# A change to a kernel

A Trainium2 kernel in raw Bass. Each change is traced through the code before it is run; then its result is given, and at the end why.

## The inputs

From the reference program:

~~~python
D_MODEL = 1024
BATCH = 1
SEQ = 256
DEPTH = 4
CHUNK = 64
N_MIXERS = 3
HEAD_DIM = 64
N_HEADS = D_MODEL // HEAD_DIM
D_FF = -(-8 * D_MODEL // (3 * 256)) * 256
RMS_EPS = 1e-6
ROPE_THETA = 10000.0
RW_DECAY_LORA = max(32, int(round(1.8 * D_MODEL ** 0.5 / 32)) * 32)
RW_AAA_LORA = max(32, int(round(1.8 * D_MODEL ** 0.5 / 32)) * 32)
RW_MV_LORA = max(32, int(round(1.3 * D_MODEL ** 0.5 / 32)) * 32)
RW_GATE_LORA = max(32, int(round(0.6 * D_MODEL ** 0.8 / 32)) * 32)
RW_GN_EPS = HEAD_DIM * 1e-5
SB_QBLOCK = 128
DS_TOPK_MAX = 256
DS_IDX_HEADS = 8
DS_IDX_DIM = 64
DS_QBLOCK = CHUNK
DS_IN_WIDTH = 3 * D_MODEL + DS_IDX_HEADS * DS_IDX_DIM + DS_IDX_DIM + DS_IDX_HEADS
N_RWKV = (DEPTH + 2) // 3
N_SB = (DEPTH + 1) // 3
N_DSA = DEPTH // 3
DEPTH_2 = 2
GRID_W = 64
CTX_LEN = 256
EPS = 1e-6
N_MOD = 9
D_FF_2 = 2816
CONV_A_W = 256
CONV_A_K = 3
SGU_W = 256
SGU_GROUPS = 4
SGU_GROUP_W = SGU_W // SGU_GROUPS
CHUNK_2 = 128
DA_HEADS = 4
DA_HEAD_DIM = 64
CONF_W = 256
def setup_inputs(seed=0):
    out = dict(first_inputs(seed))
    for name, value in second_inputs(seed + 1).items():
        if name != "x":
            out[name + "_2"] = value
    return out
def setup_inputs(seed=0):
    import zlib
    import numpy as np
    out = dict(_drawn_inputs(seed))
    spreads = {}
    factors = {'norm_mix': 3.098,
     'norm_ffn': 3.861,
     'rw_w1': 8.0,
     'rw_w2': 8.0,
     'rw_a0': 3.478,
     'rw_v0': 8.0,
     'rw_v1': 3.573,
     'rw_v2': 3.525,
     'rw_k_k': 5.325,
     'rw_k_a': 3.224,
     'rw_ln_w': 7.197,
     'rw_ln_b': 7.513,
     'ds_q_norm': 8.0,
     'ds_k_norm': 8.0,
     'norm_g_2': 4.588,
     'sgu_b_2': 56.1,
     'lam_p_2': 3.077,
     'subln_g_2': 200.0,
     'conf_db_2': 64.0,
     'conf_ln_g_2': 200.0,
     'conf_ln_b_2': 200.0,
     'final_g_2': 23.686}
    for name, (base, spread) in spreads.items():
        noise = np.random.default_rng([zlib.crc32(name.encode()), seed]).standard_normal(out[name].shape)
        drawn = base * np.exp(spread * noise) if base else spread * noise
        out[name] = jnp.asarray(drawn.astype(out[name].dtype))
    for name, factor in factors.items():
        out[name] = (out[name] * factor).astype(out[name].dtype)
    return out
~~~

## The kernel

This version passes the check below. Parts that the changes do not touch are left out, as marked.

~~~python
from contextlib import ExitStack, contextmanager
import numpy as np
import concourse.bass as bass
import concourse.mybir as mybir
F32 = mybir.dt.float32
F32R = mybir.dt.float32r
ACT = mybir.ActivationFunctionType
ALU = mybir.AluOpType
AX_X = mybir.AxisListType.X
P = 128
S = 256
TT = S // P
D = 1024
C = D // P
H = 16
DH = 64
# ... lines 17 to 19 left out
CHUNK = 64
NCH = S // CHUNK
L_W, L_A, L_G, L_V = 64, 64, 160, 32
# ... lines 23 to 30 left out
RING = 4
# ... lines 32 to 57 left out
    def after(self, eng, sem, n=1):
        have = self.at(eng, sem) + n
        self.start(eng, sem, have)
        if (sem, name_of(eng)) in self.turns:
            i, per = self.turns[sem, name_of(eng)]
            assert have > 0
            return i * per + have
        return have if have > 0 else None
# ... lines 66 to 88 left out
def dense(name, w, col, n_out, operand, kc=C, tokens_out=False):
# ... lines 90 to 93 left out
    return Projection(name, C, [(w, 0, 0, 1, 0, operand)], by_chunk=True)
def pair(name, w_a, col_a, kc_a, w_b, col_b, kc_b, n_out, operand_a, operand_b):
    return Projection(name, n_out // P, [(w_a, col_a, 0, kc_a, 0, operand_a), (w_b, col_b, 0, kc_b, 1, operand_b)])
def constants():
# ... lines 98 to 100 left out
    parts = {}
# ... lines 102 to 119 left out
    inv = (1.0 / (np.float32(10000.0) ** (np.arange(half, dtype=np.float32) / np.float32(half)))).astype(np.float32)
    ang = (np.arange(S, dtype=np.float32)[None, :] * inv[np.arange(P) % half][:, None]).astype(np.float32)
    parts["cos_head"], parts["sin_head"] = np.cos(ang), np.sin(ang)
    inv = (np.float32(10000.0) ** (-np.arange(nf, dtype=np.float32) / np.float32(nf))).astype(np.float32)
    grid = np.stack([np.arange(S) // 64, np.arange(S) % 64]).astype(np.float32)
    d = np.arange(P) % DA_D
    ang = (grid[d // (2 * nf)] * inv[d % nf][:, None]).astype(np.float32)
    parts["cos_axial"], parts["sin_axial"] = np.cos(ang), np.sin(ang)
# ... lines 128 to 141 stand in the diff
        a = np.asarray(a, np.float32)
        at[name] = (n, a.shape[1])
        cols.append(a)
        n += a.shape[1]
    return np.ascontiguousarray(np.concatenate(cols, axis=1)), at
def vector_rows():
    rows, at, n = [], {}, 0
# ... lines 149 to 151 left out
        at[name] = n
# ... lines 153 to 156 left out
    rows, at, n = [], {}, 0
    for name, k in (("conv_a_w_2", CA_K * D2), ("conf_dw_2", CF_K * D2), ("conf_db_2", D2),
                    ("conf_ln_g_2", D2), ("conf_ln_b_2", D2)):
        at[name] = n
# ... lines 161 to 163 left out
def build(nc, a, out, CONST_AT):
# ... lines 165 to 168 left out
    ADA_GROUPS = N_MOD * D // ADA_N
    ADA_FIRST = ADA_GROUPS - 4 * NCH
    ADA_SETS = 3
    with ExitStack() as ctx:
        place = [-(-nc.sbuf_base // 64) * 64]
        def sb(name, cols, dt=F32, at=None):
            off = place[0] if at is None else at
            t = nc.alloc_sbuf_tensor_at(name, [P, cols], dt, offset=off)
            if at is None:
                place[0] += -(-cols * 4 // 64) * 64
            return t
# ... lines 180 to 190 left out
        CTX = sb("CTX", C * S)
# ... lines 192 to 200 left out
        eps = sb("eps", 3)
        STD = sb("STD", S)
        RSTD = sb("RSTD", S)
        silu = [sb(f"silu{i}", S) for i in range(2)]
        hid = sb("hid", S)
        place[0] += (64 - place[0]) % 256
        w_at = []
        W = []
        for i in range(9):
            w_at.append(place[0])
            W.append(sb(f"W{i}", C * S))
        HH = sb("HH", FC * S, F32R, at=w_at[0])
        HL = sb("HL", FC * S, F32R, at=w_at[0] + FC * S * 4)
        OUTH = sb("OUTH", C * S, F32R, at=w_at[7])
        OUTL = sb("OUTL", C * S, F32R, at=w_at[8])
        SQSUM, SQLAST = (sb(f"sq{k}", S, at=w_at[5] + (C // 2 + k) * S * 4) for k in range(2))
        VF = sb("VF", C * S)
        l_at = place[0]
# ... lines 219 to 224 left out
        bank = [ctx.enter_context(nc.psum_tensor(f"bank{i}", [P, 512], F32)) for i in range(8)]
        def const(name):
            o, n = CONST_AT[name]
            return cst[:, o:o + n]
# ... lines 229 to 234 left out
        after, repeat = counts.after, counts.repeat
# ... lines 236 to 277 left out
        dve_step = sem("dve_step")
# ... lines 279 to 295 left out
        scan_in = sem("scan_in")
        gram_ready = sem("gram_ready")
        turned_ready = sem("turned_ready")
        turned_taken = sem("turned_taken")
        gram_taken = sem("gram_taken")
# ... lines 301 to 307 left out
        sol_taken = sem("sol_taken")
        chunk_out = sem("chunk_out")
        state_ready = sem("state_ready")
        y_taken = sem("y_taken")
        side_done = sem("side_done")
# ... lines 313 to 380 left out
        def plan_ffn(name, w_gate, gate_col, w_up, up_col, w_down, operand=A):
# ... lines 382 to 444 left out
        def steps_of(eng, g, per, step, peel=False, last_straight=False):
            full = g.steps // g.body
            first = 1 if peel or any(counts.at(eng, x) < 0 for x in per) else 0
            last = full - (1 if last_straight else 0)
# ... lines 449 to 474 left out
        def sp_direct(sp, name):
# ... lines 476 to 478 left out
            before = sum(x.n_panels for x in order[:order.index(g)] if not x.direct)
            for rnd in range(ADA_GROUPS):
                if rnd == 1:
                    sp.wait_ge(panels_done, before)
# ... lines 483 to 492 left out
        def sp_panels(sp, name):
# ... lines 494 to 496 left out
            def step(s, j):
                for k in range(g.pps):
                    slot = (g.p0 + j * g.pps + k) % RING
                    if behind_direct and isinstance(s, int) and s * g.pps + k < RING:
                        last = int(order[at - 1].name[3:]) * ADA_GROUPS * RING + RING * (ADA_GROUPS - ADA_SETS)
                        sp.wait_ge(direct_used, last + s * g.pps + k + 1)
# ... lines 503 to 518 left out
        def act_round(act, g, q):
            slot, n = (g.p0 + q) % RING, g.panels[q % g.pps][3] * g.width
            act.wait_ge(raw_landed[slot], after(act, raw_landed[slot], 16))
            act.activation(whi[slot][:, 0:n], raw[slot][:, 0:n], ACT.Copy).then_inc(hi_ready, 1)
        def act_panels(act, name, work=None, by_hand=False, then=None):
# ... lines 524 to 561 left out
        def act_prepare(act, host, s):
# ... lines 563 to 575 left out
            if (host, s) in ROOT_AT:
                act.wait_ge(sums_ready, after(act, sums_ready))
                act.activation(STD[:, :], bank[4][:, 0:S], ACT.Sqrt, bias=eps[:, 0:1], scale=1.0 / D).then_inc(std_ready, 1)
# ... lines 579 to 620 left out
        def act_high_parts(act, name, until):
            f = FFN[name]
            for c in range(high_made[0], until):
# ... lines 624 to 635 left out
                act.activation(AH_v[:, c, 0:S], xc, ACT.Copy, scale=f.gain(c)).then_inc(hi_part, 1)
# ... lines 637 to 757 left out
        def take_copy(dve, dst, scale=None):
            def take(s, j, banks):
                o = dst[:, bass.ds(s * S, S)]
                if scale is None:
                    dve.tensor_copy(o, banks[0][:, 0:S]).then_inc(bank_free, 1)
                else:
                    dve.tensor_scalar(o, banks[0][:, 0:S], scale, None, ALU.mult).then_inc(bank_free, 1)
            return take
        def take_tokens(dve, dst):
            def take(s, j, banks):
                for tt in range(TT):
                    dve.tensor_copy(dst[:, tt, bass.ds(s * S, S)], banks[tt][:, 0:S]).then_inc(bank_free, 1)
            return take
        def take_residual(dve, x, gate=None):
            def take(s, j, banks):
                o = x[:, bass.ds(s * S, S)]
                if gate is None:
                    dve.tensor_tensor(o, o, banks[0][:, 0:S], ALU.add).then_inc(bank_free, 1)
# ... lines 776 to 787 left out
        def act_norm(act, x, h=None, shift=None):
# ... lines 789 to 791 left out
            act.activation(STD[:, :], bank[4][:, 0:S], ACT.Sqrt, bias=eps[:, 0:1], scale=1.0 / D).then_inc(std_ready, 1)
            if h is None:
                return
            for c in range(C):
# ... lines 796 to 799 left out
                else:
                    act.activation(o, i, ACT.Copy).then_inc(hi_part, 1)
# ... lines 802 to 848 left out
        def act_ffn(act, name):
# ... lines 850 to 864 left out
            def gate(s, j, k):
                if k == 0 and isinstance(s, int) and s == 0:
                    act.wait_ge(sums_ready, after(act, sums_ready))
                    act.activation(STD[:, :], bank[4][:, 0:S], ACT.Sqrt, bias=eps[:, 0:1], scale=1.0 / D).then_inc(std_ready, 1)
# ... lines 869 to 888 left out
        def dve_ffn_explicit(dve, name):
            hidden = bank[5][:, 0:S]
            def take(s, j, banks):
                dve.wait_ge(silu_ready, after(dve, silu_ready))
                o = bass.ds(s * S, S)
                dve.tensor_tensor(hidden, silu[j % 2][:, :], banks[1][:, 0:S], ALU.mult).then_inc(bank_free, 2)
# ... lines 895 to 901 left out
        def dve_ffn(dve, name):
# ... lines 903 to 914 left out
            def step(s, j):
                banks = [bank[(g.t0 + j * g.tiles + t) % RING] for t in range(g.tiles)]
# ... lines 917 to 920 left out
                dve.tensor_tensor(bank[6][:, b * S:(b + 1) * S], banks[0][:, 0:S], RSTD[:, :], ALU.mult).then_inc(gate_ready, 1)
# ... lines 922 to 924 left out
                dve.tensor_tensor(up, banks[1][:, 0:S], RSTD[:, :], ALU.mult).then_inc(bank_free, 2)
# ... lines 926 to 954 left out
        def act_inverse_root(act, t):
            act.activation(t, t, ACT.Ln).then_inc(act_step, 1)
            act.wait_ge(act_step, after(act, act_step))
            act.activation(t, t, ACT.Exp, scale=-0.5).then_inc(root_ready, 1)
        offset = sb("offset", 4)
        log_probe = sb("log_probe", 1)
        LAM = sb("LAM", 8)
        RW_H, RW_D, RW_XA, RW_XB, RW_R, RW_K, RW_A, RW_CUM, RW_G = W[0], W[1], W[2], CTX, W[3], W[4], W[6], W[7], W[8]
        RW_T, KEPT = W[8], LAM
        RW_Q, RW_P, RW_B, RW_C, RW_Y, RW_BONUS = W[3], W[0], W[1], W[4], W[6], W[2]
# ... lines 965 to 977 stand in the diff
        ADA_VISITS = (0, 3, 6, 9, 12, 15, 18, 20)
        CENTRE = sb("CENTRE", P, at=a_at)
        CENTRED, SPREAD = bank[0:4], bank[4:8]
        FIRST_TILES = 3
        cond = sb("cond", C * 32)
# ... lines 983 to 986 left out
        def lora_parts(layer):
            parts = [("w", RW_XB, lw1, L_W), ("a", RW_XB, la1, L_A)]
# ... lines 989 to 1024 left out
        def pe_lora_out(pe, part, act_known=False):
            name = part[0]
            banks = lora_banks(name)
# ... lines 1028 to 1059 left out
        def act_lora_out(act, part, j):
            name = part[0]
            dst = {"w": RW_CUM, "a": RW_A, "v": RW_XA, "g": RW_G}[name]
            banks = lora_banks(name)
# ... lines 1064 to 1078 left out
        def act_entry(act, layer):
            if layer:
# ... lines 1081 to 1083 left out
                act.activation(STD[:, :], bank[4][:, 0:S], ACT.Sqrt, bias=eps[:, 0:1], scale=1.0 / D).then_inc(std_ready, 1)
            tile = act_panels(act, f"rw{layer}.r", by_hand=True)
            def high(c):
                act.wait_ge(mixed_ready, after(act, mixed_ready))
                act.activation(AH_v[:, c, 0:S], rw_mixed(c), ACT.Copy).then_inc(hi_part, 1)
            for c in range(C):
# ... lines 1090 to 1092 left out
                act.activation(RW_H[:, c * S:(c + 1) * S], rw_h(c), ACT.Copy).then_inc(h_copied, 1)
# ... lines 1094 to 1153 left out
        def dve_take_r(dve, layer):
            dve.wait_ge(panels_done, after(dve, panels_done, C))
            for b in range(RING):
                dve.tensor_copy(RW_R[:, b * 2 * S:(b + 1) * 2 * S], bank[b][:, :]).then_inc(bank_free, 2)
            dve.wait_ge(bank_free, tiles_of(f"rw{layer}.r"))
        def act_rwkv(act, layer):
            j = layer // 3
            parts = lora_parts(layer)
# ... lines 1162 to 1170 left out
            act.wait_ge(lora_in, after(act, lora_in, len(parts)))
            for c in range(C):
                cs, scale = slice(c * S, (c + 1) * S), vec("rw_k_k", j, c)
# ... lines 1174 to 1180 left out
            act.wait_ge(lora_taken, after(act, lora_taken, 8 * len(parts)) - 8)
# ... lines 1182 to 1190 left out
            act.activation(RW_XB[:, :], RW_CUM[:, :], ACT.Exp, scale=DECAY).then_inc(exp_ready, 1)
            act.wait_ge(exp_ready, after(act, exp_ready))
            act.activation(RW_CUM[:, :], RW_CUM[:, :], ACT.Exp, scale=-DECAY).then_inc(exp_ready, 1)
            act.wait_ge(exp_ready, after(act, exp_ready))
            for s in range(4, C):
                tile(s)
            act_ada_rows(act, bank[0], ADA_FIRST)
# ... lines 1198 to 1207 stand in the diff
                    for h, banks in zip(HALF, INV_BANKS):
                        act.wait_ge(inv_half, after(act, inv_half))
                        o, i = IT[:, h], banks[0][:, h]
                        if lv == 5:
                            o, i = blocks(o, lv, 1), blocks(i, lv, 1)
                        act.activation(o, i, ACT.Copy).then_inc(inv_half_taken, 1)
                    if ch == 1 and lv < 5:
                        if lv == 1:
                            act.wait_ge(bonus_gated, after(act, bonus_gated))
                        for c in (2 * lv - 2, 2 * lv - 1):
                            cs = slice(c * S, (c + 1) * S)
                            op = act.activation(RW_G[:, cs], RW_G[:, cs], ACT.Copy, scale=vec("rw_ln_w", layer // 3, c))
                        if lv == 4:
                            op.then_inc(gate_scaled, 1)
# ... lines 1222 to 1228 stand in the diff
                                   OUT_BANKS[k][:, h].rearrange("p (c t) -> p c t", t=CHUNK),
                                   ACT.Copy).then_inc(y_taken if ch < NCH - 1 else head_in, 1)
                act_ada_place(act, layer // 3, ADA_BANK, ADA_FIRST + 4 * ch, 4)
            out_panels = G[f"rw{layer}.out"]
            pairs = [slice(2 * p * S, 2 * (p + 1) * S) for p in range(4)]
            def squared_pair(p):
                act.wait_ge(centred, after(act, centred))
                act.activation(RW_B[:, pairs[p]], CENTRED[p][:, :], ACT.Square).then_inc(centre_squares, 1)
# ... lines 1237 to 1246 left out
            for p in range(4):
                act.wait_ge(spread_ready, after(act, spread_ready))
                act.activation(SPREAD[p][:, :], SPREAD[p][:, :], ACT.Ln, bias=eps[:, 2:3], scale=1.0 / DH).then_inc(act_step, 1)
            for p in range(4):
                act.wait_ge(act_step, after(act, act_step))
                act.activation(SPREAD[p][:, :], SPREAD[p][:, :], ACT.Exp, scale=-0.5).then_inc(root_ready, 1)
            for p in range(4):
                act.wait_ge(y_gated, after(act, y_gated))
                act.activation(OUTH[:, pairs[p]], SPREAD[p][:, :], ACT.Copy).then_inc(hi_part, 1)
# ... lines 1256 to 1275 left out
        def act_ada_rows(act, ps, groups):
            act.wait_ge(direct_used, after(act, direct_used, RING * groups))
            act.activation(ada_tok[0:32 * groups, :], ps[0:32 * groups, :], ACT.Copy).then_inc(ada_rows, 1)
# ... lines 1279 to 1295 left out
        def pe_scan(pe, layer):
            V = rw_values(layer)
            halves = [[(c, slice(DH * hh, DH * hh + DH)) for c in range(C // 2 * h, C // 2 * (h + 1)) for hh in range(2)]
                      for h in range(2)]
            heads = halves[0] + halves[1]
            visits = [0]
            SIDES = (slice(0, DH), slice(DH, 2 * DH))
            def other(r):
                return SIDES[1 - r.start // DH]
            def fill():
                ch, v = visits[0] // VISITS, visits[0] % VISITS
# ... lines 1307 to 1314 left out
            pe.wait_ge(scan_in, after(pe, scan_in))
            pe.wait_ge(ada_ready, after(pe, ada_ready))
            for ch in range(NCH):
                def tok(t, c, r):
                    return t[r, c * S + ch * CHUNK:c * S + (ch + 1) * CHUNK]
                def sq(t, c, r):
                    return t[r, c * DH:(c + 1) * DH]
                last = ch == NCH - 1
                def straight(o, stat, mov, c):
                    for r in SIDES:
                        mm = pe.matmul(sq(o, c, r), stat(c, r), mov(c, r), start=True, stop=True)
                    return mm
                def crossed(o, stat, mov, c):
                    for r, x in zip(SIDES, SIDES[::-1]):
                        mm = pe.matmul(sq(o, c, x), stat(c, r), mov(c, r), start=True, stop=True)
                    return mm
                def of(t):
# ... lines 1332 to 1355 stand in the diff
                    mm.then_inc(side_done, 1)
# ... lines 1357 to 1381 stand in the diff
                                o, y = blocks(o, lv, 1), blocks(y, lv, 1)
                            mm = pe.matmul(o, sq(LOFF, c, r), y, start=True, stop=True)
                        mm.then_inc(inv_half, 1)
# ... lines 1385 to 1391 stand in the diff
                                           start=True, stop=True)
                            if lv < 5:
                                mm = pe.matmul(blocks(sq(INV_BANKS[h][2], c, r), lv, 0), sq(IT, c, r), blocks(sq(IX, c, r), lv, 0),
                                               start=True, stop=True)
                        mm.then_inc(inv_off, 1)
                pe.wait_ge(rhs_taken, after(pe, rhs_taken))
                for h in range(2):
                    fill()
                    pe.wait_ge(inv_taken, after(pe, inv_taken))
                    for c, r in halves[h]:
# ... lines 1402 to 1432 stand in the diff
        def pe_rwkv(pe, layer):
            parts = lora_parts(layer)
            pe_entry(pe, layer)
            if layer == 0:
                pe_small_tables(pe)
            pe.wait_ge(lora_landed, after(pe, lora_landed, 16 * (9 if layer else 7)))
            pe_lora(pe, parts[0], first=True)
# ... lines 1440 to 1485 left out
        def dve_scan(dve, layer):
            def masked(dst, src, mask):
                return dve.tensor_tensor(dst.rearrange("p (c t) -> p c t", t=DH), src.rearrange("p (c t) -> p c t", t=DH),
                                         const(mask).unsqueeze(1).to_broadcast([P, dst.shape[1] // DH, DH]), ALU.mult)
            def eye_minus(t):
                v = t.rearrange("p (c t) -> p c t", t=DH)
                return dve.scalar_tensor_tensor(v, v, -1.0, const("eye64").unsqueeze(1).to_broadcast([P, C, DH]),
                                                ALU.mult, ALU.add)
            wend = WEND[:, :].rearrange("p (c n) -> p c n", n=NCH)
            for ch in range(NCH):
# ... lines 1496 to 1515 stand in the diff
                        y, dy = blocks(IY[:, h], lv, 1), blocks(banks[1][:, h], lv, 1)
                        last = dve.tensor_tensor(y, y, dy, ALU.subtract)
                        if lv < 5:
                            x, dx = blocks(IX[:, h], lv, 0), blocks(banks[2][:, h], lv, 0)
                            dve.tensor_tensor(x, x, dx, ALU.subtract)
                            last = masked(LOFF[:, h], L_[:, h], f"lower{lv + 1}")
                        last.then_inc(inv_taken, 1)
# ... lines 1523 to 1536 left out
                for k, h in enumerate(HALF):
# ... lines 1538 to 1542 left out
                    if ch:
                        dve.tensor_tensor(STATE[:, h], STATE[:, h], src, ALU.add).then_inc(dve_step, 1)
                        dve.wait_ge(dve_step, after(dve, dve_step))
                        src = STATE[:, h]
                    dve.tensor_tensor(STATE[:, h].rearrange("p (c t) -> p c t", t=DH), src.rearrange("p (c t) -> p c t", t=DH),
                                      wend[:, cs, ch:ch + 1].to_broadcast([P, C // 2, DH]), ALU.mult).then_inc(state_ready, 1)
                    dve.wait_ge(state_ready, after(dve, state_ready))
            dve.wait_ge(head_in, after(dve, head_in, 2))
        def dve_rwkv(dve, layer):
# ... lines 1552 to 1560 left out
            mixed(3, RW_XB).then_inc(lora_in, 1)
# ... lines 1562 to 1569 left out
            mixed(4, RW_XB).then_inc(lora_in, 1)
# ... lines 1571 to 1583 left out
            mixed(5, RW_XB).then_inc(lora_in, 1)
# ... lines 1585 to 1605 left out
            dve.tensor_tensor(RW_K[:, :], t[:, :], RW_K[:, :], ALU.mult).then_inc(dve_step, 1)
# ... lines 1607 to 1626 left out
            dve.wait_ge(bank_free, tiles_of(f"rw{layer}.v"))
            dve_heads(dve, lambda s, ps: dve.tensor_tensor(RW_BONUS[:, s], ps, V[:, s], ALU.mult)).then_inc(bonus_ready, 1)
            dve.wait_ge(lora_mid, after(dve, lora_mid, len(lora_parts(layer)) - 2))
            dve.wait_ge(exp_ready, after(dve, exp_ready))
            dve.wait_ge(exp_ready, after(dve, exp_ready))
            g64 = [x[:, :].rearrange("p (g t) -> p g t", t=CHUNK) for x in (kk, RW_CUM)]
            dve.tensor_tensor(g64[0][:, :, 1:CHUNK], g64[0][:, :, 1:CHUNK], g64[1][:, :, 0:CHUNK - 1], ALU.mult)
            dve.tensor_copy(WEND[:, :].unsqueeze(2), g64[1][:, :, CHUNK - 1:CHUNK])
            dve.tensor_tensor(RW_Q[:, :], RW_R[:, :], RW_CUM[:, :], ALU.mult)
            dve.tensor_tensor(RW_C[:, :], RW_K[:, :], RW_XB[:, :], ALU.mult)
            dve.tensor_tensor(b[:, :], b[:, :], RW_XB[:, :], ALU.mult).then_inc(scan_in, 1)
            dve.wait_ge(scan_in, after(dve, scan_in))
            dve_scan(dve, layer)
            yc = RW_P
            pairs = [slice(2 * p * S, 2 * (p + 1) * S) for p in range(4)]
            dve.wait_ge(gate_scaled, after(dve, gate_scaled))
            for p in range(4):
                dve.wait_ge(centre_squares, after(dve, centre_squares))
                dve.tensor_tensor(yc[:, pairs[p]], CENTRED[p][:, :], RW_G[:, pairs[p]], ALU.mult).then_inc(centred_taken, 1)
# ... lines 1646 to 1649 left out
            for p in range(4):
# ... lines 1651 to 1653 left out
                dve.tensor_tensor(SPREAD[p][:, :], SPREAD[p][:, :], RW_BONUS[:, pairs[p]], ALU.add).then_inc(y_gated, 1)
# ... lines 1655 to 1735 left out
        def act_sb(act):
# ... lines 1737 to 1740 left out
            def softplus(pair_):
# ... lines 1742 to 1744 left out
                for hd in pair_:
                    act.wait_ge(act_step, after(act, act_step))
                    act.activation(SB_SP[hd % 4], SB_SP[hd % 4], ACT.Exp, scale=-1.0).then_inc(act_step, 1)
# ... lines 1748 to 1764 left out
        def dve_sb(dve, layer):
# ... lines 1766 to 1768 left out
            def masked(hd):
                b = hd % 4
                dve.wait_ge(exps_ready, after(dve, exps_ready))
                ps = bank[SB_BANK[b]][:, 0:SB_N]
                dve.scalar_tensor_tensor(SB_SP[b], ps, 0.0, SB_SP[b], ALU.max, ALU.add).then_inc(dve_step, 1)
                dve.wait_ge(dve_step, after(dve, dve_step))
                dve.tensor_tensor(SB_MASKED[b], SB_SP[b], const("earlier"), ALU.mult).then_inc(later_in, 1)
                dve.tensor_tensor(SB_LOG[hd % 8], ps, SB_SP[b], ALU.subtract).then_inc(dve_step, 1)
                dve.wait_ge(dve_step, after(dve, dve_step))
                dve.wait_ge(later_in, after(dve, later_in))
# ... lines 1779 to 1782 left out
            def weights(hd):
                dve.wait_ge(att_raw, after(dve, att_raw))
                o = SB_LOG[hd % 8]
                dve.tensor_tensor(o, o, const("earlier"), ALU.mult).then_inc(att_ready, 1)
# ... lines 1787 to 1831 left out
        def sp_ds_small(sp):
            w = a["ds_w_in"][0]
            for k in range(2):
                sp.dma_start(
                    kiw[:, :].rearrange("p (c m) -> p c m", m=P)[:, :, k * DH:(k + 1) * DH],
                    w[:, DS_COLS:DS_COLS + DH].rearrange("(c p) m -> p c m", p=P)).then_inc(small_landed, 16)
            sp.dma_start(wiw[:, :].rearrange("p (c m) -> p c m", m=IDX_H),
                                         w[:, DS_COLS + DH:DS_COLS + DH + IDX_H].rearrange("(c p) m -> p c m", p=P)).then_inc(small_landed, 16)
        def pe_ds(pe):
# ... lines 1841 to 1852 left out
            def index(hd):
                r, c = head_rows(hd)
                if hd >= 4:
                    pe.wait_ge(idx_taken, after(pe, idx_taken))
                for qt in range(TT):
                    mm = pe.matmul(bank[4 + hd % 4][:, qt * S:(qt + 1) * S],
                                   DS_QI[r, c * S + qt * P:c * S + (qt + 1) * P], DS_QI[r, 4 * S:5 * S],
                                   start=True, stop=True)
                mm.then_inc(idx_ready, 1)
# ... lines 1862 to 1905 left out
            def turn(hd):
# ... lines 1907 to 1931 left out
        def act_ds(act):
# ... lines 1933 to 1940 left out
            def inverse_norms():
                for k in range(4):
                    act.wait_ge(ds_sums, after(act, ds_sums))
                    act.activation(bank[4 + k][:, :], bank[4 + k][:, :], ACT.Ln, bias=eps[:, 0:1],
                                   scale=1.0 / DH).then_inc(act_step, 1)
                for k in range(4):
                    act.wait_ge(act_step, after(act, act_step))
                    act.activation(bank[4 + k][:, :], bank[4 + k][:, :], ACT.Exp, scale=-0.5).then_inc(ds_roots, 1)
            def index(hd):
                act.wait_ge(idx_ready, after(act, idx_ready))
                o = bank[4 + hd % 4][:, :]
                act.activation(o, o, ACT.Relu).then_inc(idx_act, 1)
# ... lines 1953 to 1979 left out
            def turned(hd):
# ... lines 1981 to 1983 left out
                act.activation(DS_PT[hd % 2], bank[6 + hd % 2][:, :], ACT.Copy).then_inc(att_turned_taken, 1)
# ... lines 1985 to 1990 left out
        def dve_ds(dve, layer):
# ... lines 1992 to 2014 left out
            def index(hd):
                dve.wait_ge(idx_act, after(dve, idx_act))
                for qt in range(TT):
                    o = SC[:, qt * S:(qt + 1) * S]
                    op = dve.scalar_tensor_tensor(o, bank[4 + hd % 4][:, qt * S:(qt + 1) * S],
                                                  WI[:, qt * IDX_H + hd:qt * IDX_H + hd + 1], o, ALU.mult, ALU.add)
                op.then_inc(idx_taken, 1)
                dve.wait_ge(idx_taken, after(dve, idx_taken))
# ... lines 2023 to 2055 left out
            dve.tensor_scalar(WI[:, :], bank[5][:, 0:TT * IDX_H], IDX_H ** -0.5 * DH ** -0.5, None, ALU.mult).then_inc(dve_step, 1)
# ... lines 2057 to 2085 left out
            def logits(hd):
# ... lines 2087 to 2091 left out
                dve.scalar_tensor_tensor(l, bank[4 + hd % 2][:, :], DH ** -0.5, SEL, ALU.mult, ALU.add).then_inc(dve_step, 1)
# ... lines 2093 to 2158 left out
        def sp_setup(sp):
            sp.dma_start(cst[:, 0:IDENT], a["const"][:, 0:IDENT]).then_inc(const_landed, 16)
# ... lines 2161 to 2173 left out
        def sp_const_rest(sp):
            sp.dma_start(cst[:, IDENT:], a["const"][:, IDENT:]).then_inc(const_rest_landed, 16)
# ... lines 2176 to 2195 left out
        def pe_small_tables(pe):
# ... lines 2197 to 2199 left out
            pe.transpose(bank[5][:, 2 * NV2:2 * NV2 + 12], ROWS3[0:12, :], const("ident")[0:12, 0:12]).then_inc(vec_turned, 1)
# ... lines 2201 to 2230 left out
        def act_setup(act):
# ... lines 2232 to 2238 left out
            act.activation(X_SUMS, X_SUMS, ACT.Sqrt, bias=eps[:, 0:1], scale=1.0 / D).then_inc(std_ready, 1)
# ... lines 2240 to 2341 left out
        def pe_ffn_turning(pe, name, turn=None):
# ... lines 2343 to 2358 left out
        def dve_ffn_turning(dve, name, l, turn=None):
# ... lines 2360 to 2427 left out
        def pe_diff(pe, s):
            parts = keys_of(s)
# ... lines 2430 to 2440 left out
            def turn(u):
# ... lines 2442 to 2516 left out
        def pe_mix(pe, l, s):
# ... lines 2518 to 2557 left out
            scores, turn, output = pe_diff(pe, s)
            score_at, _, turn_at, output_at, last = unit_steps(s)
# ... lines 2560 to 2586 left out
        def act_mix(act, l, s):
# ... lines 2588 to 2631 left out
            score_at, _, turn_at, output_at, last = unit_steps(s)
# ... lines 2633 to 2669 left out
        def dve_mix(dve, l, s):
# ... lines 2671 to 2836 left out
            score_at, mix_at, _, output_at, last = unit_steps(s)
# ... lines 2838 to 3014 left out
    table, at = constants()
# ... lines 3016 to 3023 left out
~~~

## The check

Each version is built for the chip and then run in the instruction-level simulator with its race detector on. The run must end, and the outputs must be finite and agree with the reference within bounds. A version can fail by a data race, a semaphore race, a deadlock, NaN or inf, wrong values, a read of memory that it has not written, or a refusal by the build. The simulator fills memory that was never written with NaN and refuses most reads of bytes that still belong to an earlier tile. The race detector takes semaphore waits and drains, with what follows from them, as order. Queue order serves between TensorE's matmuls and transposes, except in the row-tile case below; on another engine it does not order a compute instruction's write after an earlier compute instruction's read, whatever the distance. It also counts as data races, when nothing orders them, two engines on one PSUM bank and 32-partition quadrant, reads included; two matmuls from different row tiles of one tiling mode into one bank and quadrant; and two Pool instructions in which different Q7 cores both read or both write the same 16 partitions, the cores being counted from each operand's start partition. A wait on an engine's compute instruction covers its earlier compute instructions. Most reads of SBUF or PSUM bytes last written under another tensor's name are refused, padding included.

## Change 1, to the kernel above

~~~diff
--- before.py
+++ after.py
@@ -128,14 +128,13 @@
     parts["earlier"] = np.concatenate([(st * P + p) < t[:, st * P:] for st in range(TT)], axis=1)
     parts["after"] = p > f
     j, i = np.arange(P)[:, None] % CHUNK, np.arange(CHUNK)[None, :]
-    parts["before"] = j < i
-    parts["upto"] = j <= i
     parts["below"] = j > i
     for lv in range(6):
         b = 2 ** lv
         parts[f"upper{lv}"] = ((j // b) % 2 == 0) & (i // b == j // b + 1)
         parts[f"lower{lv}"] = ((i // b) % 2 == 0) & (j // b == i // b + 1)
     parts["eye64"] = j == i
+    parts["past"] = np.concatenate([j < i, j <= i], axis=1)
     parts["carry"] = np.broadcast_to(t % CHUNK != 0, (P, S))
     at, cols, n = {}, [], 0
     for name, a in parts.items():
@@ -965,13 +964,18 @@
         lora_wa, lora_g, lora_gv = silu[0], silu[1], hid
         WEND = sb("WEND", C * NCH)
         Q4 = 512
-        GBQ, GCP, GCQ = (CTX[:, k * Q4:(k + 1) * Q4] for k in range(3))
-        L_, VT, BT, CT = (W[7][:, k * Q4:(k + 1) * Q4] for k in range(4))
+        GPQ = [CTX[:, k * 2 * Q4:(k + 1) * 2 * Q4].rearrange("p (c k t) -> p c k t", k=2, t=DH) for k in range(2)]
+        PQ = sb("PQ", 4 * C * S, at=w_at[0])[:, :].rearrange("p (w n) -> p w n", w=4)[:, 0:4:3, :]
+        BC = sb("BC", 4 * C * S, at=w_at[1])[:, :].rearrange("p (w n) -> p w n", w=4)
+        BC = [BC[:, 0:4:3, :], BC[:, 3::-3, :]]
         work = [sb(f"scan{k}", Q4, at=l_at + k * Q4 * 4) for k in range(7)]
-        IY, IX, IT, LOFF, RHS, SOL, STATE = (t[:, :] for t in work)
+        IY, IX, IT, LOFF, RHS, TBC1, STATE = (t[:, :] for t in work)
+        L_, VS, TBC = W[7][:, 0:Q4], [W[7][:, k * Q4:(k + 1) * Q4] for k in (1, 2)], [W[7][:, 3 * Q4:4 * Q4], TBC1]
+        PAST = const("past")
         KK_MIN = 1e-24
         HALF = [slice(h * Q4 // 2, (h + 1) * Q4 // 2) for h in range(2)]
-        INV_BANKS = [(bank[0], bank[1], bank[2]), (bank[3], bank[4], bank[6])]
+        INV_BANKS = [(bank[0], bank[3], bank[2]), (bank[1], bank[6], bank[4])]
+        GRAM_BANKS = [(bank[3], bank[2]), (bank[6], bank[4])]
         OUT_BANKS, STATE_BANKS = (bank[5], bank[4]), (bank[2], bank[6])
         ADA_BANK = bank[7]
         VISITS = 1 + 5 * 4 + 4
@@ -1198,10 +1202,13 @@
             act_lora_out(act, parts[-1], j)
             act_ada_place(act, layer // 3, bank[0], 0, ADA_FIRST)
             for ch in range(NCH):
-                for t, b in ((VT, 1), (BT, 1), (CT, 0)):
-                    if ch < NCH - 1 or t is VT:
-                        act.wait_ge(turned_ready, after(act, turned_ready))
-                        act.activation(t, bank[b][:, :], ACT.Copy).then_inc(turned_taken, 1)
+                act.wait_ge(turned_ready, after(act, turned_ready))
+                act.activation(VS[0][DH:P, :], bank[1][DH:P, :], ACT.Copy)
+                act.activation(VS[1][0:DH, :], bank[1][0:DH, :], ACT.Copy).then_inc(turned_taken, 1)
+                if ch < NCH - 1:
+                    act.wait_ge(turned_ready, after(act, turned_ready))
+                    act.activation(TBC[0], bank[1][:, :], ACT.Copy)
+                    act.activation(TBC[1], bank[0][:, :], ACT.Copy).then_inc(turned_taken, 1)
                 act.wait_ge(rhs_ready, after(act, rhs_ready))
                 act.activation(RHS, bank[5][:, :], ACT.Copy).then_inc(rhs_taken, 1)
                 for lv in range(1, 6):
@@ -1222,7 +1229,8 @@
                 act_ada_rows(act, ADA_BANK, 4)
                 for h, banks in zip(HALF, INV_BANKS):
                     act.wait_ge(sol_ready, after(act, sol_ready))
-                    act.activation(SOL[:, h], banks[0][:, h], ACT.Copy, scale=-1.0).then_inc(sol_taken, 1)
+                    for s, r in enumerate((slice(0, DH), slice(DH, P))):
+                        act.activation(VS[s][r, h], banks[0][r, h], ACT.Copy, scale=-1.0).then_inc(sol_taken, 1)
                 for k, h in enumerate(HALF):
                     act.wait_ge(chunk_out, after(act, chunk_out))
                     act.activation(v3(RW_Y)[:, k * C // 2:(k + 1) * C // 2, ch * CHUNK:(ch + 1) * CHUNK],
@@ -1332,24 +1340,24 @@
                     return lambda c, r: tok(t, c, r)
                 def eye(c, r):
                     return const("ident")[r, r]
+                def keys(c, r):
+                    return BC[SIDES.index(r)][r, :, c * S + ch * CHUNK:c * S + (ch + 1) * CHUNK]
+                def queries(c, r):
+                    return PQ[r, :, c * S + ch * CHUNK:c * S + (ch + 1) * CHUNK]
                 for c in range(C):
                     mm = straight(bank[0], of(RW_P), of(RW_B), c)
                     turn = crossed(bank[1], of(V), eye, c)
                 mm.then_inc(gram_ready, 1)
                 turn.then_inc(turned_ready, 1)
-                if ch:
-                    pe.wait_ge(state_ready, after(pe, state_ready))
-                for c in range(C):
-                    straight(bank[3], of(RW_B), of(RW_P), c)
-                    mm = crossed(bank[2], of(RW_C), of(RW_P), c)
-                mm.then_inc(gram_ready, 1)
-                if ch:
-                    pe.wait_ge(state_ready, after(pe, state_ready))
-                    pe.wait_ge(y_taken, after(pe, y_taken, 2))
-                for c in range(C):
-                    straight(bank[6], of(RW_B), of(RW_Q), c)
-                    mm = crossed(bank[4], of(RW_C), of(RW_Q), c)
-                mm.then_inc(gram_ready, 1)
+                for h in range(2):
+                    if ch:
+                        pe.wait_ge(state_ready, after(pe, state_ready))
+                    if ch and h:
+                        pe.wait_ge(y_taken, after(pe, y_taken, 2))
+                    for c, r in halves[h]:
+                        mm = pe.matmul(GRAM_BANKS[h][SIDES.index(r)][:, c % 4 * P:(c % 4 + 1) * P], keys(c, r), queries(c, r),
+                                       start=True, stop=True)
+                    mm.then_inc(gram_ready, 1)
                 if ch:
                     for c, r in heads:
                         mm = pe.matmul(sq(bank[5], c, r), tok(RW_P, c, r), sq(STATE, c, r), start=c == 0, stop=False)
@@ -1357,25 +1365,23 @@
                 pe.wait_ge(turned_taken, after(pe, turned_taken))
                 pe.wait_ge(gram_taken, after(pe, gram_taken))
                 if not last:
-                    for c in range(C):
-                        mm = straight(bank[1], of(RW_B), eye, c)
-                        turn = crossed(bank[0], of(RW_C), eye, c)
+                    for c, r in heads:
+                        mm = pe.matmul(bank[1 - SIDES.index(r)][:, c * DH:(c + 1) * DH], keys(c, r), eye(c, r), start=True, stop=True)
                     mm.then_inc(turned_ready, 1)
-                    turn.then_inc(turned_ready, 1)
                 fill()
                 pe.wait_ge(gram_taken, after(pe, gram_taken, 2))
                 if ch:
                     pe.wait_ge(side_done, after(pe, side_done))
                 for c, r in heads:
-                    x = other(r)
-                    mm = pe.matmul(sq(bank[5], c, r), sq(GCP, c, x), sq(VT, c, x), start=not ch and c == 0, stop=c == C - 1)
+                    x, s = other(r), SIDES.index(r)
+                    mm = pe.matmul(sq(bank[5], c, r), GPQ[s][x, c, 0, :], sq(VS[s], c, x), start=not ch and c == 0, stop=c == C - 1)
                 mm.then_inc(rhs_ready, 1)
                 for lv in range(1, 6):
                     for h in range(2):
                         fill()
                         pe.wait_ge(inv_taken, after(pe, inv_taken))
                         if lv == 1 and h == 0 and not last:
-                            pe.wait_ge(turned_taken, after(pe, turned_taken, 2))
+                            pe.wait_ge(turned_taken, after(pe, turned_taken))
                         for c, r in halves[h]:
                             o, y = sq(INV_BANKS[h][0], c, r), sq(IY, c, r)
                             if lv == 5:
@@ -1385,7 +1391,7 @@
                     for h in range(2):
                         fill()
                         if lv == 1 and h == 1:
-                            pe.wait_ge(gram_taken, after(pe, gram_taken))
+                            pe.wait_ge(gram_taken, after(pe, gram_taken, 2))
                         pe.wait_ge(inv_half_taken, after(pe, inv_half_taken))
                         for c, r in halves[h]:
                             mm = pe.matmul(blocks(sq(INV_BANKS[h][1], c, r), lv, 1), sq(IX, c, r), blocks(sq(IT, c, r), lv, 1),
@@ -1402,31 +1408,25 @@
                         mm = pe.matmul(sq(INV_BANKS[h][0], c, r), sq(IY, c, r), sq(RHS, c, r), start=True, stop=True)
                     mm.then_inc(sol_ready, 1)
                 firsts, lasts = (0, C // 2), (C // 2 - 1, C - 1)
-                for h in range(2):
-                    for c in range(C // 2 * h, C // 2 * (h + 1)):
-                        if not last:
-                            for r in SIDES:
-                                x = other(r)
-                                mm = pe.matmul(sq(STATE_BANKS[h], c, r), sq(CT, c, x), sq(VT, c, x), start=c in firsts, stop=False)
-                        if ch:
-                            for r in SIDES:
-                                mm = pe.matmul(sq(OUT_BANKS[h], c, r), sq(STATE, c, r), tok(RW_Q, c, r), start=c in firsts, stop=False)
-                    mm.then_inc(side_done, 1)
-                for h in range(2):
-                    pe.wait_ge(side_done, after(pe, side_done))
-                    for c, r in halves[h]:
-                        x = other(r)
-                        mm = pe.matmul(sq(OUT_BANKS[h], c, r), sq(VT, c, x), sq(GCQ, c, x), start=not ch and c in firsts, stop=False)
-                    mm.then_inc(side_done, 1)
+                if ch:
+                    for h in range(2):
+                        for c, r in halves[h]:
+                            mm = pe.matmul(sq(OUT_BANKS[h], c, r), sq(STATE, c, r), tok(RW_Q, c, r), start=c in firsts, stop=False)
+                        mm.then_inc(side_done, 1)
                 for h in range(2):
                     fill()
-                    pe.wait_ge(side_done, after(pe, side_done))
-                    pe.wait_ge(sol_taken, after(pe, sol_taken))
+                    if ch:
+                        pe.wait_ge(side_done, after(pe, side_done))
+                    pe.wait_ge(sol_taken, after(pe, sol_taken, 2))
                     for c, r in halves[h]:
-                        mm = pe.matmul(sq(OUT_BANKS[h], c, r), sq(SOL, c, r), sq(GBQ, c, r), start=False, stop=c in lasts)
+                        s = SIDES.index(r)
+                        mm = pe.matmul(sq(OUT_BANKS[h], c, r), VS[s][:, c * DH:(c + 1) * DH], GPQ[s][:, c, 1, :],
+                                       start=not ch and c in firsts, stop=c in lasts)
                     if not last:
                         for c, r in halves[h]:
-                            mm = pe.matmul(sq(STATE_BANKS[h], c, r), sq(BT, c, r), sq(SOL, c, r), start=False, stop=c in lasts)
+                            s = SIDES.index(r)
+                            mm = pe.matmul(sq(STATE_BANKS[h], c, r), TBC[s][:, c * DH:(c + 1) * DH], VS[s][:, c * DH:(c + 1) * DH],
+                                           start=True, stop=True)
                     mm.then_inc(chunk_out, 1)
             assert visits[0] == NCH * VISITS
             pe.wait_ge(ada_ready, after(pe, ada_ready))
@@ -1496,20 +1496,26 @@
                 dve.wait_ge(gram_ready, after(dve, gram_ready))
                 masked(L_, bank[0][:, :], "below")
                 masked(IX, bank[0][:, :], "lower0").then_inc(gram_taken, 1)
-                dve.wait_ge(gram_ready, after(dve, gram_ready))
-                masked(IY, bank[3][:, :], "upper0").then_inc(dve_step, 1)
                 dve.wait_ge(gram_taken, after(dve, gram_taken))
                 eye_minus(IX)
+                for h in range(2):
+                    dve.wait_ge(gram_ready, after(dve, gram_ready))
+                    for s, r in enumerate((slice(0, DH), slice(DH, P))):
+                        g = GRAM_BANKS[h][s][r, :].rearrange("p (c k t) -> p c k t", k=2, t=DH)[:, :, 0, :]
+                        y = IY[r, HALF[h]].rearrange("p (c t) -> p c t", t=DH)
+                        op = dve.tensor_tensor(y, g, const("upper0")[r, :].unsqueeze(1).to_broadcast([DH, C // 2, DH]), ALU.mult)
+                op.then_inc(dve_step, 1)
                 dve.wait_ge(dve_step, after(dve, dve_step))
                 eye_minus(IY)
                 for h in HALF:
                     masked(LOFF[:, h], L_[:, h], "lower1").then_inc(inv_taken, 1)
-                masked(GCP, bank[2][:, :], "before").then_inc(gram_taken, 2)
-                dve.wait_ge(gram_ready, after(dve, gram_ready))
-                masked(GBQ, bank[6][:, :], "upto")
-                masked(GCQ, bank[4][:, :], "upto").then_inc(gram_taken, 1)
+                for h in range(2):
+                    for s in range(2):
+                        g = GRAM_BANKS[h][s][:, :].rearrange("p (c t) -> p c t", t=P)
+                        o = GPQ[s][:, h * C // 2:(h + 1) * C // 2].rearrange("p c k t -> p c (k t)")
+                        dve.tensor_tensor(o, g, PAST.unsqueeze(1).to_broadcast([P, C // 2, P]), ALU.mult).then_inc(gram_taken, 1)
                 dve.wait_ge(inv_taken, after(dve, inv_taken, 2))
-                dve.wait_ge(gram_taken, after(dve, gram_taken, 3))
+                dve.wait_ge(gram_taken, after(dve, gram_taken, 4))
                 for lv in range(1, 6):
                     for h, banks in zip(HALF, INV_BANKS):
                         dve.wait_ge(inv_off, after(dve, inv_off))
~~~

### Trace

1. Inventory, in diff order.
 - `constants`: `before` and `upto` become one 128-column `past`, placed after `eye64`.
 - Names: `GPQ` (CTX, 2 × 1024 columns); `PQ` (new tensor at `w_at[0]`, 4·C·S columns); `BC` (new tensor at `w_at[1]`, same size); `VS` and `TBC` over W[7] and `scan5`; `INV_BANKS` reordered; `GRAM_BANKS` added.
 - ACT: V is turned into halves of `VS`, `TBC` is filled from banks 1 and 0, and solutions go into `VS` (`sol_taken` twice per half).
 - PE: `keys` and `queries`; grams in two halves into banks 3/2 and 6/4; turning of B and C; right side from `GPQ`/`VS`; waits on `turned_taken` and `gram_taken`; output and state as K=128 products.
 - DVE: `IY` by halves and sides; `GPQ` masked in four writes, each raising `gram_taken`.

2. Space and shapes. Each W is C·S·4 = 8192 bytes, so W0..W8 are contiguous at a 64-byte granule. `PQ` spans W0..W3 and its slice `0:4:3` is W0 and W3, that is RW_P and RW_Q. `BC` spans W1..W4, and its slice picks W1 and W4, RW_B and RW_C. Both tensors are placed with `at`, so `place` does not grow. The constants keep the same number of columns. `GPQ` takes 2048 columns of CTX, which has exactly 2048. Extents hold.

3. Do the halves of the K=128 products agree? Side 0 keys are [B, C]: partitions 0..63 of its gram carry B and 64..127 carry C. Side 1 uses `3::-3`, giving [C, B]. `VS[0]` has the solution in rows 0..63 and V in 64..127; `VS[1]` is the reverse. B meets the solution and C meets V on both sides. `TBC[0]` comes from bank 1, which gets side 0 (`1 - SIDES.index(r)`), so that agrees too. Whether the builder takes the negative slice cannot be told from the printed lines; the VectorE requirement of unit steps belongs only to its fast modes and does not bear on a TensorE operand.

4. Row tiles. Side 0 runs in rows 0..63 and writes bank 3 or 6; side 1 runs in rows 64..127 and writes bank 2 or 4. The PSUM page of the Trainium skill says different row tiles may not write one bank and quadrant at the same time. Gram writes and turns are separated by side, so they do not meet. Crossed products in bank 5 use different output quadrants for different sides.

5. Who writes the bytes that `keys` and `queries` read? Among the printed writes before the scan are `dve.tensor_tensor(RW_Q[:, :], RW_R[:, :], RW_CUM[:, :], ALU.mult)`, where RW_Q is W[3], and `dve.tensor_tensor(RW_C[:, :], RW_K[:, :], RW_XB[:, :], ALU.mult)`, where RW_C is W[4]. These write under the names W3 and W4. Nothing printed in this path writes under `PQ` or `BC`; both appear only as views for PE reads. `pe.wait_ge(scan_in, ...)` orders the data in time, but the tensor name differs.

6. Is a second name over the same bytes allowed? The check refuses most reads of bytes last written under another tensor's name. `HH`, `OUTH` and `scan{k}` are other placed tensors; the `scan{k}` views are filled under their own names before reads (`IX` by `masked(IX, ...)`, `RHS` by ACT). `PQ` and `BC` differ: for layer 0, ch 0, h 0, c 0, the matmul takes `BC[0][0:64, :, 0:64]`, bytes last written as W1 and W4, and `PQ[0:64, :, 0:64]`, bytes last written as W0 and W3. The W3 and W4 writes are seen directly. That read is refused, on every schedule.

7. `gram_taken` counts. DVE raises it once after `IX`, then in order h0s0, h0s1, h1s0, h1s1: values 1, 2, 3, 4, 5. PE in ch 0 waits for 1, then `after(pe, gram_taken, 2)` = 3, and at lv 1, h 1 for 5. Totals per chunk are 5 and 5, so there is no drift; DVE waits 1 and 4.

8. Does value 3 suffice for the right side? The matmuls after it run `for c, r in heads`, c = 0..7, reading `GPQ[s][x, c, 0, :]`. Columns of c = 4..7 are written by the DVE writes that raise 4 and 5. The old code had `masked(GCP, ...).then_inc(gram_taken, 2)`, which covered all of it. `turned_taken` is from ACT, and does not cover these writes. What `fill` waits on is partly left out, but nothing printed closes this. So heads 4..7 race with the masking: a second fault, met after the gram matmuls of step 6.

9. Other counts. `turned_taken` per non-last chunk: raised 2, waited 1 + 1. `sol_taken`: raised 2 per half, waited 2. `side_done` for ch > 0: raised 1 + 2, waited 1 + 2; for ch 0 none. `chunk_out`: one per half as before. All balance.

10. Removed order. Off-diagonal level-1 products for h 0 write banks 3 and 2, whose `GPQ` reads ended at value 3; for h 1 they write banks 6 and 4 after value 5. Bank 1 for h 1 and bank 0 for h 0 follow the second `turned_taken`. `eye_minus(IY)` follows `dve_step`, whose increment rides the last `IY` write. `VS` gets new V only after ACT waited for `chunk_out`. Those places hold.

11. Weighing. Two faults stand: the aliased reads through `PQ` and `BC`, certain in the first gram matmul of the first chunk, and the unordered `GPQ` reads of heads 4..7 some instructions later. The first is met first and ends the run as a read of bytes belonging to another tensor. Should the simulator let the aliases through, the race would be the expected report. The forecast is a refused read.

Verdict before the run: it reads memory that it has not written, or goes out of bounds (chance of passing: 4 in 100).

### Result

The version was refused by the build.

~~~text
AssertionError: matmul: the stationary operand (lhsT) lowers to [[8192, 64], [6144, 2], [1, 64]], which must be a [K, M] pattern with exactly one free dimension (got 3 dims including the partition dim); slice or rearrange lhsT so its free dims merge (the compiler back end: "RHS AP can only have one free dimension")
  line 2993, in build: @block.tensor
  line 2996, in _: pe_rwkv(pe, 0)
  line 1466, in pe_rwkv: pe_scan(pe, layer)
  line 1358, in pe_scan: mm = pe.matmul(GRAM_BANKS[h][SIDES.index(r)][:, c % 4 * P:(c % 4 + 1) * P], keys(c, r), queries(c, r),
~~~

## Trying a fix

The message rejects `keys(c, r)` as the stationary operand. `PQ` and `BC` have 4·C·S = 8192 columns, hence the row pitch; blocks 0 and 3 lie 3·2048 = 6144 elements apart, so `[6144, 2], [1, 64]` cannot merge into one free dimension. The line that set it off is the `BC` slice `0:4:3`, used as `lhsT`. The turning matmul hands over the same `keys` and would fail likewise. A repair can use one 64-column run per stationary: B to output partitions `r`, C to `other(r)`, which keeps the stacked layout and all K=128 products. Separate reads through `RW_P`, `RW_Q`, `RW_B` and `RW_C` also remove the foreign-name reads of steps 5 and 6. Reordering the W tensors would reach left-out users. Step 8's unordered `GPQ` reads are mended by waiting for all four masks before the right side.

~~~diff
--- before.py
+++ after.py
@@ -966,7 +966,4 @@
         Q4 = 512
         GPQ = [CTX[:, k * 2 * Q4:(k + 1) * 2 * Q4].rearrange("p (c k t) -> p c k t", k=2, t=DH) for k in range(2)]
-        PQ = sb("PQ", 4 * C * S, at=w_at[0])[:, :].rearrange("p (w n) -> p w n", w=4)[:, 0:4:3, :]
-        BC = sb("BC", 4 * C * S, at=w_at[1])[:, :].rearrange("p (w n) -> p w n", w=4)
-        BC = [BC[:, 0:4:3, :], BC[:, 3::-3, :]]
         work = [sb(f"scan{k}", Q4, at=l_at + k * Q4 * 4) for k in range(7)]
         IY, IX, IT, LOFF, RHS, TBC1, STATE = (t[:, :] for t in work)
@@ -1342,7 +1339,7 @@
                     return const("ident")[r, r]
                 def keys(c, r):
-                    return BC[SIDES.index(r)][r, :, c * S + ch * CHUNK:c * S + (ch + 1) * CHUNK]
+                    return (r, tok(RW_B, c, r)), (other(r), tok(RW_C, c, r))
                 def queries(c, r):
-                    return PQ[r, :, c * S + ch * CHUNK:c * S + (ch + 1) * CHUNK]
+                    return tok(RW_P, c, r), tok(RW_Q, c, r)
                 for c in range(C):
                     mm = straight(bank[0], of(RW_P), of(RW_B), c)
@@ -1356,6 +1353,8 @@
                         pe.wait_ge(y_taken, after(pe, y_taken, 2))
                     for c, r in halves[h]:
-                        mm = pe.matmul(GRAM_BANKS[h][SIDES.index(r)][:, c % 4 * P:(c % 4 + 1) * P], keys(c, r), queries(c, r),
-                                       start=True, stop=True)
+                        for x, key in keys(c, r):
+                            for k, query in enumerate(queries(c, r)):
+                                n = c % 4 * P + k * DH
+                                mm = pe.matmul(GRAM_BANKS[h][SIDES.index(r)][x, n:n + DH], key, query, start=True, stop=True)
                     mm.then_inc(gram_ready, 1)
                 if ch:
@@ -1367,8 +1366,9 @@
                 if not last:
                     for c, r in heads:
-                        mm = pe.matmul(bank[1 - SIDES.index(r)][:, c * DH:(c + 1) * DH], keys(c, r), eye(c, r), start=True, stop=True)
+                        for x, key in keys(c, r):
+                            mm = pe.matmul(sq(bank[1 - SIDES.index(r)], c, x), key, eye(c, r), start=True, stop=True)
                     mm.then_inc(turned_ready, 1)
                 fill()
-                pe.wait_ge(gram_taken, after(pe, gram_taken, 2))
+                pe.wait_ge(gram_taken, after(pe, gram_taken, 4))
                 if ch:
                     pe.wait_ge(side_done, after(pe, side_done))
@@ -1391,6 +1391,4 @@
                     for h in range(2):
                         fill()
-                        if lv == 1 and h == 1:
-                            pe.wait_ge(gram_taken, after(pe, gram_taken, 2))
                         pe.wait_ge(inv_half_taken, after(pe, inv_half_taken))
                         for c, r in halves[h]:
~~~

Every stationary is now one 64-column run under the name that wrote it, and in the gram products and the turns of B and C each side keeps its own bank, so the row tiles of these products do not meet one another. `gram_taken` still totals five per chunk: TensorE waits for one and then four, and the masks need nothing from the right side, so no deadlock follows. The remaining risk is an ordering or start-flag fault in left-out lines or in the K=128 accumulation, hidden so far because the build stopped first. Chance of passing: 77 in 100.

The patched version passed the check.

The run confirms that the build takes the single-run operands and that the patched version passes, though not on a chip. It does not prove the separate-name reads or the wait for 4 alone. The shape is cured. Given up are the merged gram and turning products, now four and two matmuls per head, as many as before the change, and the overlap of the right-side products of `c` = 0..3 with the later masks. The K=128 output and state products stay. "Reordering the W tensors would reach left-out users" guesses at left-out lines.

## Why change 1 failed

The rule that decides comes from the build's own message: `lhsT` must be a [K, M] pattern with one free dimension. Two separated column blocks cannot be walked as one. Before the change each gram and turning product took its stationary from one tensor through `tok`, a single run of 64 columns, so the rule was always met.

On a chip. The build refuses this version, so no program exists and nothing reaches a chip.

The trace in hindsight. Step 3 went wrong. It asked only whether the builder takes the negative slice, left that open, and never wrote out the free dimensions of `keys(c, r)`. Side 0, with its positive step, fails already. Step 2 had found W0..W8 contiguous at 8192 bytes each, which gives the gap between the blocks. The level products also hint at the rule: `blocks(...)` is applied to their outputs and moving operands, while their stationary operands are plain `sq` slices.

The aliasing of steps 5 and 6 rests on the check's own text, but reads come after the build, so no run showed it. Step 11 was therefore wrong to forecast it as the fault met first. The patched version removes `PQ` and `BC` and reads each tensor under the name that wrote it.

The race of step 8 holds by the printed counts, unless a left-out line orders it, and no run showed it either. The patched version waits for all four masks, value 5 in the first chunk, before the right side.

To carry over. When a change takes a matmul's stationary operand from a view with more than one free dimension, write out its [step, count] list and check that everything after the partition merges into one free dimension; do this before tracing semaphores.
